# A change to a kernel

A Trainium2 kernel in Tile for eight cores. Each change is traced through the code before it is run; then its result is given, and at the end why.

## The inputs

From the reference program:

~~~python
D_MODEL = 1024
BATCH = 1
SEQ = 512
DEPTH = 1
CTX_LEN = 256
GRID_W = 64
ATTN_HEADS = 8
ATTN_KV_HEADS = 2
ATTN_GROUP = ATTN_HEADS // ATTN_KV_HEADS
HEAD_DIM = 128
ROPE_AXIS_DIM = HEAD_DIM // 2
ROPE_THETA = 10000.0
Q_BLOCK = 128
GDN_HEADS = 8
GDN_DK = 128
GDN_DV = 128
GDN_CHUNK = 64
SHORT_CONV = 3
D_FF = 2816
FFN_CONV = 3
NORM_EPS = 1e-6
ATTN_Q_W = ATTN_HEADS * HEAD_DIM
ATTN_KV_W = ATTN_KV_HEADS * HEAD_DIM
GDN_QK_W = GDN_HEADS * GDN_DK
GDN_V_W = GDN_HEADS * GDN_DV
GDN_CONV_W = 2 * GDN_QK_W + GDN_V_W
IN_SPLITS = (ATTN_KV_W, ATTN_KV_W, GDN_CONV_W, 2 * GDN_HEADS, 2 * GDN_HEADS, ATTN_Q_W, GDN_V_W, 2 * D_MODEL)
CTX_COLS = 2 * ATTN_KV_W + GDN_CONV_W + 4 * GDN_HEADS
IN_COLS = CTX_COLS + ATTN_Q_W + GDN_V_W + 2 * D_MODEL
kernel_name = 'hybrid_gqa_gdn_convffn_prefix_block'
_drawn_inputs = setup_float32
def setup_float32(seed: int = 0) -> dict:
    key = jax.random.key(0)
    ks = jax.random.split(key, 22)
    f32 = jnp.float32
    def dense(k, shape, fan_in, s=1.0):
        return s * (fan_in ** -0.5) * jax.random.normal(k, shape, f32)
    dt = jnp.exp(jax.random.uniform(ks[10], (DEPTH, 2, GDN_HEADS), f32,
                                    minval=math.log(1e-3), maxval=math.log(1e-1)))
    return {
        'x': jax.random.normal(ks[0], (BATCH, SEQ, D_MODEL), f32),
        'c': jax.random.normal(ks[1], (BATCH, D_MODEL), f32),
        'ctx': jax.random.normal(ks[2], (BATCH, CTX_LEN, D_MODEL), f32),
        'c_ctx': jax.random.normal(ks[3], (D_MODEL,), f32),
        'w_mod': dense(ks[4], (DEPTH, D_MODEL, 6 * D_MODEL), D_MODEL, 0.5),
        'b_mod': 0.02 * jax.random.normal(ks[5], (DEPTH, 6 * D_MODEL), f32),
        'w_in': dense(ks[6], (DEPTH, D_MODEL, IN_COLS), D_MODEL),
        'q_norm_w': 1.0 + 0.05 * jax.random.normal(ks[7], (DEPTH, HEAD_DIM), f32),
        'k_norm_w': 1.0 + 0.05 * jax.random.normal(ks[8], (DEPTH, HEAD_DIM), f32),
        'conv_qkv_w': dense(ks[9], (DEPTH, SHORT_CONV, GDN_CONV_W), SHORT_CONV),
        'a_log': jnp.log(jax.random.uniform(ks[11], (DEPTH, 2, GDN_HEADS), f32, minval=1.0, maxval=16.0)),
        'dt_bias': dt + jnp.log(-jnp.expm1(-dt)),
        'gdn_norm_w': 1.0 + 0.05 * jax.random.normal(ks[12], (DEPTH, GDN_DV), f32),
        'w_pa': dense(ks[13], (DEPTH, ATTN_Q_W, D_MODEL), ATTN_Q_W),
        'w_pd': dense(ks[14], (DEPTH, GDN_V_W, D_MODEL), GDN_V_W),
        'w_out': dense(ks[15], (DEPTH, D_MODEL, D_MODEL), D_MODEL),
        'w_up': dense(ks[16], (DEPTH, D_MODEL, 2 * D_FF), D_MODEL),
        'ffn_conv_w': dense(ks[17], (DEPTH, FFN_CONV, 2 * D_FF), FFN_CONV),
        'ffn_conv_b': 0.02 * jax.random.normal(ks[18], (DEPTH, 2 * D_FF), f32),
        'w_down': dense(ks[19], (DEPTH, D_FF, D_MODEL), D_FF),
        'final_norm_w': 1.0 + 0.05 * jax.random.normal(ks[20], (D_MODEL,), f32),
    }
def setup_float32(seed=0):
    import zlib
    import numpy as np
    out = dict(_drawn_inputs(seed))
    spreads = {}
    factors = {'ctx': 5.821,
     'c_ctx': 3.131,
     'b_mod': 2.933,
     'q_norm_w': 8.0,
     'k_norm_w': 8.0,
     'gdn_norm_w': 8.0,
     'ffn_conv_b': 8.0}
    for name, (base, spread) in spreads.items():
        noise = np.random.default_rng([zlib.crc32(name.encode()), seed]).standard_normal(out[name].shape)
        drawn = base * np.exp(spread * noise) if base else spread * noise
        out[name] = jnp.asarray(drawn.astype(out[name].dtype))
    for name, factor in factors.items():
        out[name] = (out[name] * factor).astype(out[name].dtype)
    return out
def setup_inputs():
    return {k: jnp.asarray(v).astype(jnp.bfloat16) for k, v in setup_float32(0).items()}
~~~

## The kernel

This version passes the check below. Parts that the changes do not touch are left out, as marked.

~~~python
import numpy as np
import ml_dtypes
import concourse.bass as bass
from concourse import mybir
BF = mybir.dt.bfloat16
F32 = mybir.dt.float32
ALU = mybir.AluOpType
ACTF = mybir.ActivationFunctionType
AX = mybir.AxisListType
GROUPS = [list(range(8))]
EPS = 1e-6
ARENA = 206 * 1024
def input_shard_spec():
    r = ("core_a", "core_b", "hbm")
    return {
        "a_log": (None, None, r),
        "dt_bias": (None, None, r),
        "w_down": (None, r, None),
    }
def _consts():
    i = np.arange(128)
    ident = np.eye(128)
    tri_f = (i[:, None] <= i[None, :]).astype(np.float64)
    tri_b = (i[:, None] >= i[None, :]).astype(np.float64)
    str_f = (i[:, None] > i[None, :]).astype(np.float64)
    str_b = (i[:, None] < i[None, :]).astype(np.float64)
    ones = np.ones((128, 128))
    blocks = [ident, ones, tri_f, tri_b, str_f, str_b]
    for d in range(2):
        col = (i % 2) == d
        tgt = i + (1 if d == 0 else -1)
        blocks.append(ident - ((i[None, :] == tgt[:, None]) & col[:, None]))
    for d in range(2):
        for lv in range(1, 7):
            b = 1 << lv
            cols = i[((i // b) % 2) == d]
            tgt = (cols // b) + (1 if d == 0 else -1)
            blocks.append((i[:, None] == cols[None, :]).astype(np.float64) - ((i[:, None] // b) == tgt[None, :]))
    cb = np.concatenate(blocks, axis=1).astype(ml_dtypes.bfloat16)
    pair = ((i[:, None] % 32) == (i[None, :] % 32)).astype(np.float32)
    n = 512
    rows = n // 64
    rid = np.repeat(np.arange(rows, dtype=np.float32), 64)
    cid = np.tile(np.arange(64, dtype=np.float32), rows)
    inv = (np.float32(10000.0) ** (-np.arange(0, 64, 2, dtype=np.float32) / np.float32(64))).astype(np.float32)
    ang = np.stack([rid[:, None] * inv, cid[:, None] * inv], axis=1)
    cos, sin = np.cos(ang), np.sin(ang)
    C = np.stack([cos, cos], axis=2).reshape(n, 128)
    S = np.stack([-sin, sin], axis=2).reshape(n, 128)
    C = C.reshape(4, 128, 128).transpose(1, 0, 2).reshape(128, 512)
    S = S.reshape(4, 128, 128).transpose(1, 0, 2).reshape(128, 512)
    cf = np.concatenate([pair, C, S], axis=1).astype(np.float32)
    return cb, cf
class Arena:
    def __init__(self, pool, size):
        self.pool, self.size, self.used, self.peak, self.where = pool, size, [], 0, {}
    def reserve(self, off, n, a, b):
        self.used.append((off, n, a, b, "reserved"))
    def tile(self, shape, dt, name, a, b, at=None, forced=False):
        n = int(np.prod(shape[1:])) * (4 if dt == F32 else 2)
        n = (n + 31) // 32 * 32
        busy = sorted((o, o + m) for o, m, x, y, _ in self.used if not (y < a or x > b))
        off = 0
        if at is not None:
            off = at
            assert forced or all(hi <= off or off + n <= lo for lo, hi in busy), (name, off, n)
        for lo, hi in busy if at is None else ():
            if off + n <= lo:
                break
            off = max(off, hi)
        assert off + n <= self.size, (name, n, off, a, b)
        self.used.append((off, n, a, b, name))
        self.peak = max(self.peak, off + n)
        self.where[name] = off
        return self.pool.tile(list(shape), dt, name=name, offset=off)
def kernel(tc, ins, outs):
    nc = tc.nc
    cb_np, cf_np = _consts()
    cb_d = nc.inline_tensor(cb_np, name="cbconst")
    cf_d = nc.inline_tensor(cf_np, name="cfconst")
    eye_d = nc.inline_tensor(np.eye(8).astype(ml_dtypes.bfloat16), name="eyeconst")
    x = ins["x"][0]
    ctx = ins["ctx"][0]
    w_in = ins["w_in"][0]
    w_mod = ins["w_mod"][0]
    w_up = ins["w_up"][0]
    out = outs[0][0]
    A = nc.scalar
    V = nc.vector
    G = nc.gpsimd
    S = nc.sync
    PE = nc.tensor
    pid = S.partition_id()
    vpid = V.partition_id()
    from contextlib import ExitStack
    with ExitStack() as es:
        sb = es.enter_context(tc.sbuf_pool(name="sb", bufs=1))
        es_p = ExitStack()
        PP = {}
        def pools():
            PP["s"] = es_p.enter_context(tc.psum_pool(name="ps", bufs=5))
            PP["f"] = es_p.enter_context(tc.psum_pool(name="pf", bufs=3))
# ... lines 103 to 105 left out
        def T(name, shape, dt=BF, st=None, to=None, at=None, forced=False):
            return ar.tile(shape, dt, name, st, st if to is None else to, at, forced)
        NOSYNC = mybir.DependencyInfo(mybir.DependencyClass.NoSync, mybir.DependencyReason.DATA)
        phase = {"pre": None, "cur": []}
        def table(name, after=None):
            pre = A.preload_act_table_set(name)
            if after is not None:
                tc.add_manual_dep(pre.ins, after.ins.name, NOSYNC, reason="act table order")
            for i_ in phase["cur"]:
                tc.add_manual_dep(pre.ins, i_.ins.name, NOSYNC, reason="act table order")
            phase["pre"], phase["cur"] = pre, [pre]
        def act(*a, **k):
            i_ = A.activation(*a, **k)
            tc.add_manual_dep(i_.ins, phase["pre"].ins.name, NOSYNC, reason="act table order")
            phase["cur"].append(i_)
            return i_
        SILU_SET, LNEXP, EXPT = "silu_and_others", "natural_log_exp_and_others", "exp_and_others"
        epsc = {}
        def eps_col(v):
            return epsc[v][:]
        def rpow(out_, in_):
            n = in_.shape[1]
            return G.tensor_tensor(out_, in_, eps_col(-0.5)[0:in_.shape[0]].to_broadcast([in_.shape[0], n]), ALU.pow)
        def chain(*ins_):
            for a_, b_ in zip(ins_, ins_[1:]):
                tc.add_manual_dep(b_.ins, a_.ins.name, NOSYNC, reason="engine order")
        def rsqrt(out_, in_, scale, eps, st):
            src = T(f"rsq{nc.next_id()}", [128, in_.shape[1]], F32, st, st + 1)
            return V.tensor_scalar(src[:], in_, scale, eps, ALU.mult, ALU.add), rpow(out_, src[:])
        def sigmoid_tile(out_, in_, tmp):
            act(tmp, in_, ACTF.Exp, scale=-1.0)
            act(tmp, tmp, ACTF.Ln, bias=eps_col(1.0))
            act(out_, tmp, ACTF.Exp, scale=-1.0)
        def PS(shape=(128, 512), dt=F32):
            return PP["s"].tile(list(shape), dt, name="psg", tag="psg")
        def PF(shape=(128, 512), dt=F32):
            return PP["f"].tile(list(shape), dt, name="psf", tag="psf")
        def warm(n, rhs, after):
            junk = PS()
            prev = after
            for _ in range(n):
                i_ = PE.matmul(junk[:, 0:rhs.shape[1]], ident, rhs, start=True, stop=True)
                chain(prev, i_)
                prev = i_
            return i_
        def a2a(dst, src, stream):
            with tc.collective(replica_groups=GROUPS, shared_outs=[dst], sems=1, stream=stream) as cc:
                (rv,) = cc.sems
                inc = cc.remote_dma_broadcast_einops(dst, src, remote_sem=rv, rearrange="R p S f -> S p R f")
                cc.wait_inc(rv, inc, acquire=[dst])
        def ag(dst, src, stream):
            with tc.collective(replica_groups=GROUPS, shared_outs=[dst], sems=1, stream=stream) as cc:
                (rv,) = cc.sems
                inc = cc.remote_dma_broadcast_einops(dst, src, remote_sem=rv, repeat="R p f -> S p R f")
                cc.wait_inc(rv, inc, acquire=[dst])
        rowsc = T("rowsc", [16, 128], BF, 0)
        A.dma_start(out=rowsc[0:8, :], in_=ins["c"][0].rearrange("(a f) -> a f", f=128))
        A.dma_start(out=rowsc[8:16, :], in_=ins["c_ctx"][:].rearrange("(a f) -> a f", f=128))
        cb = T("cb", [128, 256], BF, 0, 9)
        A.dma_start(out=cb[:], in_=cb_d[:, 0:256])
        xt = [T(f"xt{i}", [128, 1024], BF, 0) for i in range(6)]
        XORD = [2, 3, 4, 5, 0, 1]
        def xload(i):
            S.dma_start(out=xt[i][:], in_=ctx[128 * i:128 * i + 128, :] if i < 2 else x[128 * i - 256:128 * i - 128, :])
        for i in XORD[:2]:
            xload(i)
        wm1 = T("wm1", [128, 8, 256], BF, 0)
        S.dma_start(out=wm1[:], in_=w_mod[:, bass.ds(pid * 256, 256)].rearrange("(k p) c -> p k c", p=128))
        rowsb = T("rowsb", [48, 128], BF, 0)
        S.dma_start(out=rowsb[:], in_=ins["b_mod"][0].rearrange("(a f) -> a f", f=128))
        rowsw = T("rowsw", [9, 128], BF, 0)
        for j in range(3):
            S.dma_start(out=rowsw[3 * j:3 * j + 3, :],
                        in_=ins["conv_qkv_w"][0][:, bass.ds(pid * 128 + 1024 * j, 128)])
        for i in XORD[2:]:
            xload(i)
        def wload(name, off, to):
            t = T(name, [128, 8, 128], BF, 0, to)
            i_ = S.dma_start(out=t[:], in_=w_in[:, bass.ds(off, 128)].rearrange("(k p) c -> p k c", p=128))
            if name != "wgk":
                held(i_)
            return t
        wgk = wload("wgk", pid * 128 + 1536, 1)
        hold = []
        def held(i_):
            if hold:
                tc.add_manual_dep(i_.ins, hold[0].ins.name, NOSYNC, reason="load order")
            else:
                hold.append(i_)
            return i_
        wdb32 = T("wdb32", [128, 8, 32], BF, 0, 1)
        held(S.dma_start(out=wdb32[:], in_=w_in[:, 3584:3616].rearrange("(k p) c -> p k c", p=128)))
        oneh = T("oneh", [128, 8], BF, 0, 1)
        held(S.dma_start(out=oneh[:], in_=eye_d[bass.ds(pid, 1), :].partition_broadcast(128)))
        al = T("al", [128, 2], BF, 0, 2)
        held(S.dma_start(out=al[:], in_=ins["a_log"][0].rearrange("a b -> (a b)").partition_broadcast(128)))
        dtb = T("dtb", [128, 2], BF, 0, 2)
        held(S.dma_start(out=dtb[:], in_=ins["dt_bias"][0].rearrange("a b -> (a b)").partition_broadcast(128)))
        wgv = wload("wgv", pid * 128 + 2560, 1)
        cm = T("cm", [128, cb_np.shape[1] - 256], BF, 0, 4)
        held(S.dma_start(out=cm[:], in_=cb_d[:, 256:cb_np.shape[1]]))
        wgq = wload("wgq", pid * 128 + 512, 4)
        wz = wload("wz", pid * 128 + 4640, 4)
        kvh = pid // 4
        waq = wload("waq", pid * 128 + 3616, 4)
        wak = wload("wak", kvh * 128, 4)
        wav = wload("wav", kvh * 128 + 256, 4)
        pairt = T("pairt", [128, 128], F32, 0, 9)
        held(S.dma_start(out=pairt[:], in_=cf_d[:, 0:128]))
        ctabt = T("ctabt", [128, 512], F32, 0, 4)
        held(S.dma_start(out=ctabt[:], in_=cf_d[:, 128:640]))
        stabt = T("stabt", [128, 512], F32, 0, 4)
        held(S.dma_start(out=stabt[:], in_=cf_d[:, 640:1152]))
        qw = T("qw", [128, 128], BF, 0, 4)
        held(S.dma_start(out=qw[:], in_=ins["q_norm_w"][0].partition_broadcast(128)))
        kw = T("kw", [128, 128], BF, 0, 4)
        held(S.dma_start(out=kw[:], in_=ins["k_norm_w"][0].partition_broadcast(128)))
        gnw = T("gnw", [128, 128], BF, 0, 4)
        held(S.dma_start(out=gnw[:], in_=ins["gdn_norm_w"][0].partition_broadcast(128)))
        xs = T("xs", [64, 1024], BF, 0, 4)
        held(S.dma_start(out=xs[:], in_=x[bass.ds(pid * 64, 64), :]))
        wm2 = T("wm2", [128, 8, 512], BF, 0, 5)
        held(S.dma_start(out=wm2[:], in_=w_mod[:, bass.ds(pid * 512 + 2048, 512)].rearrange("(k p) c -> p k c", p=128)))
        rows2 = T("rows2", [8, 352], BF, 0, 6)
        FT = [(0, 128), (128, 128), (256, 96)]
        for gv in range(2):
            held(S.dma_start(out=rows2[4 * gv:4 * gv + 3, :], in_=ins["ffn_conv_w"][0][:, bass.ds(pid * 352 + 2816 * gv, 352)]))
            held(S.dma_start(out=rows2[4 * gv + 3:4 * gv + 4, :], in_=ins["ffn_conv_b"][0:1, bass.ds(pid * 352 + 2816 * gv, 352)]))
        fwb = T("fwb", [128, 256], BF, 0, 9)
        for h in range(4):
            held(S.dma_start(out=fwb[32 * h:32 * h + 32, :],
                        in_=ins["final_norm_w"][256 * h:256 * h + 256].partition_broadcast(32)))
        def bigload(name, src, a, b, at=None):
            t = T(name, [128, 8, 1024], BF, a, b, at)
            held(S.dma_start(out=t[:], in_=src.rearrange("(k p) c -> p k c", p=128)))
            return t
        ident = cb[:, 0:128]
        ones = cb[:, 128:256]
        tri = [cm[:, 0:128], cm[:, 128:256]]
        strict = [cm[:, 256:384], cm[:, 384:512]]
        mask0 = [cm[:, 512:640], cm[:, 640:768]]
        def lvmask(d, lv):
            o = 768 + (d * 6 + lv - 1) * 64
            return cm[:, o:o + 64]
        pair = pairt[:]
        ctab = ctabt[:]
        stab = stabt[:]
        for v in (EPS, 1.0, 128 * EPS, -0.5):
            t = T(f"eps{len(epsc)}", [128, 1], F32, 0, 9)
            V.memset(t[:], v)
# ... lines 256 to 261 left out
        for t, n in ((xkl, 512), (xvl, 512), (xql, 512), (xkc, 256), (xvc, 256)):
            G.memset(t[:, 0:1], 0.0)
            G.memset(t[:, n + 1:n + 2], 0.0)
        def transp(out_ap, in_ap):
            return PE.transpose(out_ap, in_ap, ident)
        table(LNEXP)
# ... lines 268 to 283 left out
        SYNC = mybir.DependencyInfo(mybir.DependencyClass.Sync, mybir.DependencyReason.DATA)
        tc.add_manual_dep(hold[0].ins, m1s_w.ins.name, SYNC, reason="the modulation gather goes first")
# ... lines 286 to 304 left out
        for n_, i in enumerate(XORD):
# ... lines 306 to 333 left out
        hT = T("hT", [128, 8, 768], BF, 0, 4)
# ... lines 335 to 364 left out
        def proj_col(w, tok0, n, P=PS):
            t = P((128, n))
            for k in range(8):
                PE.matmul(t[:], w[:, k, :], hT[:, k, tok0:tok0 + n], start=(k == 0), stop=(k == 7))
            return t
# ... lines 370 to 380 left out
        for i_ in (V.tensor_copy(dtf[:], dtb[:]), V.tensor_copy(alf[:], al[:])):
            tc.add_manual_dep(i_.ins, ht_w.ins.name, NOSYNC, reason="after the modulation")
# ... lines 383 to 396 left out
        HALF = [[0, 1, 2], [3, 4, 5]]
        table(EXPT)
        def conv_tok(xl, xc, j0, chunks, P=PS):
            t = P((128, len(chunks), 128))
            for n_, c in enumerate(chunks):
                src, o = (xc, c * 128) if c < 2 else (xl, (c - 2) * 128)
                for j in range(3):
                    PE.matmul(t[:, n_, :], src[:, o + j:o + j + 128], dg[:, j0 + j, :], start=(j == 0), stop=(j == 2))
            return t
# ... lines 406 to 414 left out
        tnh = T("tnh", [128, 6, 128], F32, 1)
        def silu_conv(dst, xl, xc, j0, chunks, P=PS):
            y = conv_tok(xl, xc, j0, chunks, P)
            a, b = chunks[0], chunks[-1] + 1
            act(tnh[:, a:b, :], y[:], ACTF.Tanh)
            V.scalar_tensor_tensor(dst[:, a:b, :], tnh[:, a:b, :], 1.0, y[:], ALU.add, ALU.mult)
# ... lines 421 to 437 left out
        HALF = [[0, 1, 2], [3, 4, 5]]
# ... lines 439 to 465 left out
        STR = [(0, 0), (1, 0), (0, 3), (1, 3)]
        def half(ap, lv, sel):
            return ap.rearrange("p (m two b) -> p m two b", two=2, b=1 << lv)[:, :, sel, :]
        def halfu(ap, lv, sel):
            return ap.rearrange("p u (m two b) -> p u m two b", two=2, b=1 << lv)[:, :, :, sel, :]
        TB = [T(f"TB{s}", [128, 2, 3, 128], BF, 2, 4) for s in range(4)]
        Tm = [TB[s][:, 0, :, :] for s in range(4)]
        TT = [TB[s][:, 1, :, :] for s in range(4)]
        def TTc(d, c):
            return TT[d + 2 * (c // 3)][:, c % 3, :]
        def both(s, lv, sc):
            ap = TB[s][:]
            b = 1 << lv
            return bass.AP(ap.tensor, ap.offset + sc * b,
                           [list(ap.ap[0]), [384 + (1 - 2 * sc) * b, 2], [2 * b, 192 // b], [1, b]])
        ATI = [T(f"ATI{s}", [128, 3, 128], BF, 2, 3) for s in range(4)]
# ... lines 482 to 491 left out
        Q = [PS((128, 2, 3, 64)) for s in range(4)]
# ... lines 493 to 536 left out
        g_v2 = G.tensor_tensor(v2[:], vv[:], nk[:].unsqueeze(2).to_broadcast([128, 6, 128]), ALU.mult)
# ... lines 538 to 564 left out
        UW = [T(f"UW{d}", [128, 6, 256], BF, 4, 5) for d in range(2)]
        ORD = [[0, 1, 2, 3, 4, 5], [1, 0, 5, 4, 3, 2]]
        for pr in range(3):
            for d in range(2):
# ... lines 569 to 573 left out
                for n_, c in enumerate(cs):
                    if d == 0 and pr < 2:
                        V.tensor_scalar(UW[d][:, c, :], xp[:, n_, :], brk[:, d, c:c + 1], None, ALU.mult)
                    else:
                        A.mul(UW[d][:, c, :], xp[:, n_, :], brk[:, d, c:c + 1])
        MT = [T(f"MT{d}", [128, 6, 128], BF, 4) for d in range(2)]
        st = [[None] * 6 for _ in range(2)]
        mps = []
        for d in range(2):
            mp = PS((128, 4, 128))
            mps.append(mp)
            for n_ in range(4):
                c = ORD[d][1 + n_]
                PE.matmul(mp[:, n_, :], UW[d][:, c, 128:256], kd[d][:, c, :], start=True, stop=True)
        for n_ in range(4):
            for d in range(2):
                c = ORD[d][1 + n_]
                V.scalar_tensor_tensor(MT[d][:, c, :], ident, gl[:, d, c:c + 1], mps[d][:, n_, :], ALU.mult, ALU.subtract)
        for step in range(5):
            for d in range(2):
                c = ORD[d][step]
                sp_ = PS((128, 128))
                PE.matmul(sp_[:], kd[d][:, c, :], UW[d][:, c, 0:128], start=True, stop=(step == 0))
                if step > 0:
                    PE.matmul(sp_[:], MT[d][:, c, :], st[d][step][:], start=False, stop=True)
                s_new = T(f"st{d}_{step + 1}", [128, 128], BF, 4, 5)
                A.copy(s_new[:], sp_[:])
                st[d][step + 1] = s_new
        Qp = [T(f"Qp{d}", [128, 512], BF, 4, 5) for d in range(2)]
        for d in range(2):
            qp = PS()
            for l in range(4):
                PE.matmul(qp[:, 128 * l:128 * l + 128], UW[d][:, 2 + l, 128:256], pT[d][:, 128 * l:128 * l + 128], start=True, stop=True)
            V.tensor_tensor(Qp[d][:], qE[d][:], qp[:], ALU.subtract)
        def proj_tok(w, i, po):
            for k in range(8):
                PE.matmul(po, hT[:, k, 128 * i:128 * i + 128], w[:, k, :], start=(k == 0), stop=(k == 7))
        wgate = [bigload(f"wgate{g}", w_in[:, 5664 + 1024 * g:6688 + 1024 * g], 1, 4 + g) for g in range(2)]
        wpa = bigload("wpa", ins["w_pa"][0], 3, 6)
        wpd = bigload("wpd", ins["w_pd"][0], 4, 6)
        fa = T("fa", [128, 4, 128], F32, 3, 5)
        fb = T("fb", [128, 4, 128], F32, 3, 5)
        fc = T("fc", [128, 4, 128], F32, 3, 5)
        flat = lambda t: t[:].rearrange("p a b -> p (a b)")
        def rope(xn, a_, b_, o_):
            g_ = G.tensor_tensor(a_[:], xn[:], ctab.rearrange("p (l f) -> p l f", l=4), ALU.mult)
            for h in range(2):
                V.tensor_tensor(b_[:].rearrange("p l (a h f) -> p (l a) h f", a=2, h=2)[:, :, h, :],
                                xn[:].rearrange("p l (a h f) -> p (l a) h f", a=2, h=2)[:, :, 1 - h, :],
                                stab.rearrange("p (l a h f) -> p (l a) h f", l=4, a=2, h=2)[:, :, h, :], ALU.mult)
            V.tensor_tensor(o_[:], a_[:], b_[:], ALU.add)
            return g_
        def raw_gain(po, n, dst, w, ss):
            V.tensor_tensor(dst[:], po[:], w[:].unsqueeze(1).to_broadcast([128, n, 128]), ALU.mult)
            for a in range(n):
                A.activation(sqa[:, 0:128], po[:, a, :], ACTF.Square, accum_out=ss[:, a:a + 1])
        kps = PF((128, 4, 128))
        for l in range(4):
            proj_tok(wak, 2 + l, kps[:, l, :])
        kn = T("kn", [128, 4, 128], F32, 3, 5)
        kss = T("akss", [128, 6], F32, 3, 5)
        rkk = T("akr", [128, 6], F32, 3, 5)
        raw_gain(kps, 4, kn, kw, kss[:, 2:6])
        g_rope = rope(kn, fa, fc, kn)
        av = T("av", [128, 6, 128], BF, 3, 5)
        for g in range(2):
            vp = PF((128, 3, 128))
            for n_ in range(3):
                proj_tok(wav, 3 * g + n_, vp[:, n_, :])
            A.copy(av[:, 3 * g:3 * g + 3, :], vp[:])
        kcp = PF((128, 2, 128))
        for l in range(2):
            proj_tok(wak, l, kcp[:, l, :])
        knc = T("knc", [128, 2, 128], F32, 3, 5)
        raw_gain(kcp, 2, knc, kw, kss[:, 0:2])
        _, g_rkk = rsqrt(rkk[:], kss[:], 1.0 / 128, EPS, 3)
        kr = T("ako", [128, 6, 128], BF, 3, 5)
        for a in range(6):
            A.mul(kr[:, a, :], knc[:, a, :] if a < 2 else kn[:, a - 2, :], rkk[:, a:a + 1])
        qpz = PF((128, 4, 128))
        for l in range(4):
            proj_tok(waq, 2 + l, qpz[:, l, :])
        qss2 = T("aqss", [128, 4], F32, 3, 5)
        nrq = T("nrq", [128, 4], F32, 3, 5)
        rq = T("rq", [128, 4], F32, 3, 5)
        raw_gain(qpz, 4, fb, qw, qss2)
        qr = T("aqo", [128, 4, 128], BF, 3, 5)
        g_ropq = rope(fb, fa, fc, qr)
        _, g_rq = rsqrt(rq[:], qss2[:], 1.0, 128 * EPS, 3)
        V.tensor_scalar(nrq[:], rq[:], -1.0, None, ALU.mult)
        chain(g_rope, g_rkk, g_ropq, g_v2)
        fz = T("fz", [128, 4, 128], F32, 3, 5)
        gz = T("gz", [128, 4, 128], BF, 3, 6)
        zp = PF((128, 4, 128))
        for l in range(4):
            proj_tok(wz, 2 + l, zp[:, l, :])
        act(fz[:], zp[:], ACTF.Tanh, scale=0.5)
        V.scalar_tensor_tensor(fz[:], fz[:], 1.0, zp[:], ALU.add, ALU.mult)
        G.tensor_tensor(gz[:], fz[:], gnw[:].unsqueeze(1).to_broadcast([128, 4, 128]), ALU.mult)
        akT = T("akT", [128, 6, 128], BF, 3, 5)
        tp = PF((128, 6, 128), BF)
        for l in range(6):
            transp(tp[:, l, :], kr[:, l, :])
        V.tensor_copy(akT[:], tp[:])
        tp = PF((128, 4, 128), BF)
        for l in range(4):
            transp(tp[:, l, :], qr[:, l, :])
        aqT = T("aqT", [128, 4, 128], BF, 3, 5)
        V.tensor_copy(aqT[:], tp[:])
        tp = PF((128, 8, 64), BF)
        for k in range(8):
            xs_mm = PE.transpose(tp[:, k, :], xs[:, 128 * k:128 * k + 128], ident[0:64, 0:64])
        xsT = T("xsT", [128, 8, 64], BF, 3, 6)
        V.tensor_copy(xsT[:], tp[:])
        hsT = T("hsT", [128, 8, 64], BF, 3, 5)
        V.tensor_copy(hsT[:], hT[:, :, bass.ds(vpid * 64 + 256, 64)])
        def merge_mm(po, m0, n, w, rhs, o=0):
            for m in range(n):
                for k in range(8):
                    i_ = PE.matmul(po[:, m + o, :], w[:, k, 128 * (m0 + m):128 * (m0 + m) + 128], rhs[:, k, :],
                                   start=(k == 0), stop=(k == 7))
            return i_
        g0p = PF((128, 8, 64))
        merge_mm(g0p, 0, 8, wgate[0], hsT)
        gt0 = T("gt0", [128, 8, 64], F32, 3, 6)
        g0_w = act(gt0[:], g0p[:], ACTF.Tanh, scale=0.5)
        PTt = T("PTt", [128, 6, 512], BF, 5)
        akf = akT[:].rearrange("p c f -> p (c f)")
        es_p.close()
        es_a = ExitStack()
        p2 = es_a.enter_context(tc.psum_pool(name="p2", bufs=2))
        p1 = es_a.enter_context(tc.psum_pool(name="p1", bufs=3))
        pc_ = es_a.enter_context(tc.psum_pool(name="pc", bufs=1))
        def P1(shape, dt=F32):
            return p1.tile(list(shape), dt, name="p1", tag="p1")
        gt_ = [gt0]
        def gate(g, t):
            gt = T(f"gt{g}", [128, 8, 64], F32, 3, 6)
            av_o.append(act(gt[:], t[:], ACTF.Tanh, scale=0.5))
            gt_.append(gt)
# ... lines 714 to 718 left out
        aoT = T("aoT", [128, 512], BF, 5)
        rb = T("rb", [128, 512], F32, 5)
        dv, av_o, pe = [], [], []
        ts = [slice(128 * l, 128 * l + 128) for l in range(4)]
        col = lambda l, j: smx[:, 4 * l + j:4 * l + j + 1]
        scp = [None] * 4
        def rbp(l):
            return scp[2 + l % 2][:, l // 2, 384:512]
        def scores(l):
            sc_ = p2.tile([128, 2, 512], F32, name="p2", tag="p2")
            scp[l] = sc_
            for g in range(2):
                pe.append(PE.matmul(sc_[:, g, 0:384], aqT[:, l, :], akf[:, 384 * g:384 * g + 384], start=True, stop=True))
            dv.append(V.tensor_reduce(col(l, 0), sc_[:, :, 0:384], AX.XY, ALU.max))
            dv.append(V.tensor_scalar(col(l, 1), col(l, 0), nrq[:, l:l + 1], None, ALU.mult))
            av_o.append(act(pms[l][:].rearrange("p (g f) -> p g f", g=2), sc_[:, :, 0:384], ACTF.Exp,
                            bias=col(l, 1), scale=rq[:, l:l + 1], accum_out=col(l, 2)))
        def turned(l):
            tp = P1((128, 6, 128), BF)
            for c in range(6):
                pe.append(PE.transpose(tp[:, c, :], pms[l][:, 128 * c:128 * c + 128], ident))
            return tp
        def inverse(l):
            dv.append(V.reciprocal(col(l, 3), col(l, 2)))
            G.tensor_tensor(dgf[:, l, :], ident, col(l, 3).to_broadcast([128, 128]), ALU.mult)
        def spread(l):
            pe.append(PE.matmul(rbp(l), onef[:], dgf[:, l, :], start=True, stop=True))
        def values(l):
            for c in range(6):
                pe.append(PE.matmul(aop[:, ts[l]], av[:, c, :], PTt[:, c, ts[l]], start=(c == 0), stop=(c == 5)))
        def result(l, eng, lst):
            lst.append(eng(rb[:, ts[l]], rbp(l)))
            dv.append(V.tensor_tensor(aoT[:, ts[l]], aop[:, ts[l]], rb[:, ts[l]], ALU.mult))
        scores(0)
        scores(1)
        op = pc_.tile([128, 4, 128], F32, name="pco", tag="pco")
        for l in range(4):
            c = 2 + l
            for d in range(2):
                op_mm = PE.matmul(op[:, l, :], pT[d][:, 128 * l:128 * l + 128], UW[d][:, c, 0:128], start=(d == 0), stop=False)
            for d in range(2):
                op_mm = PE.matmul(op[:, l, :], Qp[d][:, 128 * l:128 * l + 128], st[d][ORD[d].index(c)][:], start=False, stop=(d == 1))
        pe.append(op_mm)
        sso = T("sso", [128, 4], F32, 4, 5)
        fo = T("fo", [128, 4], F32, 4, 5)
        for l in range(4):
            av_o.append(A.activation(sqa[:, 0:128], op[:, l, :], ACTF.Square, accum_out=sso[:, l:l + 1]))
        g1p = P1((128, 8, 64))
        pe.append(merge_mm(g1p, 0, 4, wgate[1], hsT))
        inverse(0)
        scores(2)
        x_ = av_o.pop()
        tp0 = turned(0)
        av_o.append(A.copy(PTt[:, :, ts[0]], tp0[:]))
        av_o.append(x_)
        inverse(1)
        dv.append(V.tensor_tensor(fo[:], sso[:], e3[:], ALU.add))
        dv.append(V.tensor_scalar(fo[:], fo[:], 4.0 / 128, None, ALU.mult))
        rpow(fo[:], fo[:])
        scores(3)
        tp1 = turned(1)
        dv.append(V.tensor_copy(PTt[:, :, ts[1]], tp1[:]))
        pe.append(merge_mm(g1p, 4, 4, wgate[1], hsT, 4))
        inverse(2)
        m2_ps = P1((128, 4))
        for j in range(4):
            for k in range(8):
                pe.append(PE.matmul(m2_ps[:, j:j + 1], wm2[:, k, 128 * j:128 * j + 128], cT[:, k:k + 1], start=(k == 0), stop=(k == 7)))
        m2s = T("m2s", [128, 4], F32, 3, 5)
        m2s_w = V.tensor_copy(m2s[:], m2_ps[:])
        dv.append(m2s_w)
        m2a = T("m2a", [128, 8, 4], F32, 3, 5)
        ag(m2a[:], m2s[:], "m2")
        go = T("go", [128, 4, 128], BF, 4, 5)
        for l in range(4):
            dv.append(V.scalar_tensor_tensor(go[:, l, :], op[:, l, :], fo[:, l:l + 1], gz[:, l, :], ALU.mult, ALU.mult))
        aop = pc_.tile([128, 512], F32, name="pco", tag="pco")
        tp2 = turned(2)
        dv.append(V.tensor_copy(PTt[:, :, ts[2]], tp2[:]))
        inverse(3)
        tp3 = turned(3)
        av_o.append(A.copy(PTt[:, 0:3, ts[3]], tp3[:, 0:3, :]))
        dv.append(V.tensor_copy(PTt[:, 3:6, ts[3]], tp3[:, 3:6, :]))
        values(0)
        values(1)
        spread(0)
        spread(2)
        spread(1)
        values(2)
        spread(3)
        values(3)
        tp = P1((128, 4, 128), BF)
        for l in range(4):
            pe.append(transp(tp[:, l, :], go[:, l, :]))
        goT = T("goT", [128, 512], BF, 4, 5)
        goT_w = V.tensor_copy(goT[:], tp[:].rearrange("p a b -> p (a b)"))
        dv.append(goT_w)
        gall = T("gall", [128, 8, 64], BF, 4, 6, ar.where["Y0"], True)
        a2a(gall[:], goT[:].rearrange("p (s f) -> p s f", s=8), "gdn")
        rbv = rb[:].rearrange("p (j e f) -> p e j f", j=2, e=2)
        for e_ in range(2):
            av_o.append(A.copy(rbv[:, e_], scp[2 + e_][:, :, 384:512]))
        dv.append(V.tensor_tensor(aoT[:], aop[:], rb[:], ALU.mult))
        gate(1, g1p)
        ao_w = dv[-1]
        pt_w = av_o[-1]
        chain(*dv)
        chain(*av_o)
        chain(*pe)
        wo = T("wo", [128, 8, 1024], BF, 5, 6, ar.where["wgate0"])
        wo_l = S.dma_start(out=wo[:], in_=ins["w_out"][0].rearrange("(k p) c -> p k c", p=128))
        tc.add_manual_dep(wo_l.ins, g0_w.ins.name, SYNC, reason="the gather goes first")
        wup = []
        for gv in range(2):
            t = T(f"wup{gv}", [128, 8, 352], BF, 6, 7, ar.where["wgate1"] + 5632 * gv)
            wu_l = S.dma_start(out=t[:], in_=w_up[:, bass.ds(pid * 352 + 2816 * gv, 352)].rearrange("(k p) c -> p k c", p=128))
            wup.append(t)
            tc.add_manual_dep(wu_l.ins, ao_w.ins.name, SYNC, reason="the exchange goes first")
        wdn = T("wdn", [128, 3, 1024], BF, 5, 8)
        wd = ins["w_down"][0]
        wdn_l = S.dma_start(out=wdn[:, 0:2, :], in_=wd[0:256, :].rearrange("(k p) c -> p k c", p=128))
        S.dma_start(out=wdn[0:96, 2, :], in_=wd[256:352, :])
        mod2 = T("mod2", [128, 32], F32, 3, 8)
        V.tensor_tensor(mod2[:], m2a[:].rearrange("p r j -> p (r j)"), smT[:, 16:48], ALU.add)
        V.tensor_scalar(mod2[:, 16:24], mod2[:, 16:24], 1.0, None, ALU.add)
        V.tensor_scalar(mod2[:, 0:8], mod2[:, 0:8], 0.5, None, ALU.mult)
        es_a.close()
        pools()
        aall = T("aall", [128, 8, 64], BF, 3, 6)
        a2a(aall[:], aoT[:].rearrange("p (s f) -> p s f", s=8), "att")
        ydp = PS((128, 8, 64))
        merge_mm(ydp, 0, 8, wpd, gall)
        yd = T("yd", [128, 8, 64], F32, 5, 6)
        V.scalar_tensor_tensor(yd[:], gt_[1][:], 1.0, ydp[:], ALU.add, ALU.mult)
        ya = T("ya", [128, 8, 64], F32, 5, 6)
        for g in range(2):
            yap = PF((128, 4, 64))
            mm = merge_mm(yap, 4 * g, 4, wpa, aall)
            V.scalar_tensor_tensor(ya[:, 4 * g:4 * g + 4, :], gt_[0][:, 4 * g:4 * g + 4, :], 1.0, yap[:], ALU.add, ALU.mult)
        yy = T("yy", [128, 8, 64], BF, 6)
        for g in range(2):
            V.tensor_tensor(yy[:, 4 * g:4 * g + 4, :], yd[:, 4 * g:4 * g + 4, :], ya[:, 4 * g:4 * g + 4, :], ALU.add)
        table(LNEXP, pt_w)
        x1 = T("x1", [128, 8, 64], F32, 6)
        x1q = T("x1q", [128, 8, 64], BF, 6)
        for g in range(2):
            wop = PS((128, 4, 64))
            merge_mm(wop, 4 * g, 4, wo, yy)
            for n_ in range(4):
                m = 4 * g + n_
                V.scalar_tensor_tensor(x1[:, m, :], wop[:, n_, :], mod2[:, m:m + 1], xsT[:, m, :], ALU.mult, ALU.add)
            A.activation(x1q[:, 4 * g:4 * g + 4, :], x1[:, 4 * g:4 * g + 4, :], ACTF.Square)
        ssp = PS((128, 64))
        for m in range(8):
            ss_mm = PE.matmul(ssp[:], ones, x1q[:, m, :], start=(m == 0), stop=(m == 7))
        rr = T("rr", [128, 64], F32, 6)
        act(rr[:], ssp[:], ACTF.Ln, scale=1.0 / 1024, bias=eps_col(EPS))
        act(rr[:], rr[:], ACTF.Exp, scale=-0.5)
        xr = T("xr", [128, 8, 64], F32, 6)
# ... lines 878 to 880 left out
        for g in range(2):
            V.tensor_tensor(xr[:, 4 * g:4 * g + 4, :], x1[:, 4 * g:4 * g + 4, :], rr[:].unsqueeze(1).to_broadcast([128, 4, 64]), ALU.mult)
            for m in range(4 * g, 4 * g + 4):
                if m % 2 == 0:
                    V.tensor_scalar(h2s[:, m, :], xr[:, m, :], mod2[:, 16 + m:17 + m], mod2[:, 8 + m:9 + m], ALU.mult, ALU.add)
                else:
                    act(h2s[:, m, :], xr[:, m, :], ACTF.Identity, bias=mod2[:, 8 + m:9 + m], scale=mod2[:, 16 + m:17 + m])
        for pc in range(2):
            x1v = x1[:, :, 32 * pc:32 * pc + 32].rearrange("p (a b) t -> p b a t", b=2)
            V.tensor_copy(x1h[:, pc], x1v)
            V.tensor_tensor(x1l[:, pc], x1v, x1h[:, pc], ALU.subtract)
        h2 = [T(f"h2{g}", [128, 8, 256], BF, 4, 7, ar.where["Y0"] + 1024 + 4096 * g, True) for g in range(2)]
        for g in range(2):
            ag(h2[g][:], h2s[:, 4 * g:4 * g + 4, :].rearrange("p k t -> p (k t)"), f"h2{g}")
# ... lines 895 to 926 left out
        dst = []
# ... lines 928 to 968 left out
~~~

## The check

Each version is built for the chip and then run in the instruction-level simulator with its race detector on. The run must end, and the outputs must be finite and agree with the reference within bounds. A version can fail by a data race, a semaphore race, a deadlock, NaN or inf, wrong values, a read of memory that it has not written, or a refusal by the build. The simulator fills memory that was never written with NaN and refuses most reads of bytes that still belong to an earlier tile. Tile gives a tile its slot at its first write; tiles of one tag take their slots in the order in which the code first writes them, while other ready work may be reordered; a deadlock over slots is found when the kernel is built. The race detector takes semaphore waits and drains, with what follows from them, as order. Queue order serves between TensorE's matmuls and transposes, except in the row-tile case below; on another engine it does not order a compute instruction's write after an earlier compute instruction's read, whatever the distance. It also counts as data races, when nothing orders them, two engines on one PSUM bank and 32-partition quadrant, reads included; two matmuls from different row tiles of one tiling mode into one bank and quadrant; and two Pool instructions in which different Q7 cores both read or both write the same 16 partitions, the cores being counted from each operand's start partition. A wait on an engine's compute instruction covers its earlier compute instructions. Most reads of SBUF or PSUM bytes last written under another tensor's name are refused, padding included.

## Change 1, to the kernel above

~~~diff
--- before.py
+++ after.py
@@ -49,8 +49,10 @@
     S = np.stack([-sin, sin], axis=2).reshape(n, 128)
     C = C.reshape(4, 128, 128).transpose(1, 0, 2).reshape(128, 512)
     S = S.reshape(4, 128, 128).transpose(1, 0, 2).reshape(128, 512)
+    kt = np.concatenate([np.stack([cos, cos], axis=2).reshape(n, 128), np.stack([-sin, sin], axis=2).reshape(n, 128)], axis=1)
+    kt = np.concatenate([np.tile(np.concatenate([np.ones(128), np.zeros(128)]), (256, 1)), kt], axis=0).astype(np.float32)
     cf = np.concatenate([pair, C, S], axis=1).astype(np.float32)
-    return cb, cf
+    return cb, cf, kt
 class Arena:
     def __init__(self, pool, size):
         self.pool, self.size, self.used, self.peak, self.where = pool, size, [], 0, {}
@@ -75,7 +77,8 @@
         return self.pool.tile(list(shape), dt, name=name, offset=off)
 def kernel(tc, ins, outs):
     nc = tc.nc
-    cb_np, cf_np = _consts()
+    cb_np, cf_np, kt_np = _consts()
+    kt_d = nc.inline_tensor(kt_np, name="ktconst")
     cb_d = nc.inline_tensor(cb_np, name="cbconst")
     cf_d = nc.inline_tensor(cf_np, name="cfconst")
     eye_d = nc.inline_tensor(np.eye(8).astype(ml_dtypes.bfloat16), name="eyeconst")
@@ -206,10 +209,11 @@
         held(S.dma_start(out=cm[:], in_=cb_d[:, 256:cb_np.shape[1]]))
         wgq = wload("wgq", pid * 128 + 512, 4)
         wz = wload("wz", pid * 128 + 4640, 4)
-        kvh = pid // 4
         waq = wload("waq", pid * 128 + 3616, 4)
-        wak = wload("wak", kvh * 128, 4)
-        wav = wload("wav", kvh * 128 + 256, 4)
+        wkv = T("wkv", [128, 8, 512], BF, 0, 3)
+        held(S.dma_start(out=wkv[:], in_=w_in[:, 0:512].rearrange("(k p) c -> p k c", p=128)))
+        ktab = T("ktab", [128, 256], F32, 0, 4)
+        held(S.dma_start(out=ktab[:], in_=kt_d[bass.ds(((pid * 6) // 8) * 128, 128), :]))
         pairt = T("pairt", [128, 128], F32, 0, 9)
         held(S.dma_start(out=pairt[:], in_=cf_d[:, 0:128]))
         ctabt = T("ctabt", [128, 512], F32, 0, 4)
@@ -624,32 +628,39 @@
             V.tensor_tensor(o_[:], a_[:], b_[:], ALU.add)
             return g_
         def raw_gain(po, n, dst, w, ss):
-            V.tensor_tensor(dst[:], po[:], w[:].unsqueeze(1).to_broadcast([128, n, 128]), ALU.mult)
+            V.tensor_tensor(dst[:], po if po.shape[1] == 2 else po[:], w[:].unsqueeze(1).to_broadcast([128, n, 128]), ALU.mult)
             for a in range(n):
                 A.activation(sqa[:, 0:128], po[:, a, :], ACTF.Square, accum_out=ss[:, a:a + 1])
-        kps = PF((128, 4, 128))
-        for l in range(4):
-            proj_tok(wak, 2 + l, kps[:, l, :])
-        kn = T("kn", [128, 4, 128], F32, 3, 5)
-        kss = T("akss", [128, 6], F32, 3, 5)
-        rkk = T("akr", [128, 6], F32, 3, 5)
-        raw_gain(kps, 4, kn, kw, kss[:, 2:6])
-        g_rope = rope(kn, fa, fc, kn)
-        av = T("av", [128, 6, 128], BF, 3, 5)
+        hkv = T("hkv", [128, 8, 128], BF, 3, 4)
+        V.tensor_copy(hkv[:], hT[:, :, bass.ds(((vpid * 6) // 8) * 128, 128)])
+        kvp = PF((128, 4, 128))
+        for k in range(8):
+            PE.matmul(kvp[:].rearrange("p a f -> p (a f)"), hkv[:, k, :], wkv[:, k, :], start=(k == 0), stop=(k == 7))
+        kvs = T("kvs", [128, 8, 2, 128], BF, 3, 4)
+        kvall = T("kvall", [128, 8, 256], BF, 3, 5)
+        kn = T("kn", [128, 2, 128], F32, 3, 4)
+        kss = T("akss", [128, 2], F32, 3, 4)
+        rkk = T("akr", [128, 2], F32, 3, 4)
+        raw_gain(kvp[:, 0:2, :], 2, kn, kw, kss)
         for g in range(2):
-            vp = PF((128, 3, 128))
-            for n_ in range(3):
-                proj_tok(wav, 3 * g + n_, vp[:, n_, :])
-            A.copy(av[:, 3 * g:3 * g + 3, :], vp[:])
-        kcp = PF((128, 2, 128))
+            A.copy(kvs[:, 4 * g:4 * g + 4, 1, :], kvp[:, 2 + g, :].unsqueeze(1).to_broadcast([128, 4, 128]))
+        _, g_rkk = rsqrt(rkk[:], kss[:], 1.0 / 128, EPS, 3)
+        g_rope = G.tensor_tensor(fa[:, 0:2, :], kn[:], ktab[:, 0:128].unsqueeze(1).to_broadcast([128, 2, 128]), ALU.mult)
+        for h in range(2):
+            for l in range(2):
+                V.tensor_tensor(fc[:, l, :].rearrange("p (a h f) -> p a h f", a=2, h=2)[:, :, h, :],
+                                kn[:, l, :].rearrange("p (a h f) -> p a h f", a=2, h=2)[:, :, 1 - h, :],
+                                ktab[:, 128:256].rearrange("p (a h f) -> p a h f", a=2, h=2)[:, :, h, :], ALU.mult)
+        V.tensor_tensor(kn[:], fa[:, 0:2, :], fc[:, 0:2, :], ALU.add)
+        kr = T("ako", [128, 2, 128], BF, 3, 4)
+        for a in range(2):
+            A.mul(kr[:, a, :], kn[:, a, :], rkk[:, a:a + 1])
+        tp = PF((128, 2, 128), BF)
         for l in range(2):
-            proj_tok(wak, l, kcp[:, l, :])
-        knc = T("knc", [128, 2, 128], F32, 3, 5)
-        raw_gain(kcp, 2, knc, kw, kss[:, 0:2])
-        _, g_rkk = rsqrt(rkk[:], kss[:], 1.0 / 128, EPS, 3)
-        kr = T("ako", [128, 6, 128], BF, 3, 5)
-        for a in range(6):
-            A.mul(kr[:, a, :], knc[:, a, :] if a < 2 else kn[:, a - 2, :], rkk[:, a:a + 1])
+            transp(tp[:, l, :], kr[:, l, :])
+        for g in range(2):
+            V.tensor_copy(kvs[:, 4 * g:4 * g + 4, 0, :], tp[:, g, :].unsqueeze(1).to_broadcast([128, 4, 128]))
+        a2a(kvall[:], kvs[:].rearrange("p s w f -> p s (w f)"), "kv")
         qpz = PF((128, 4, 128))
         for l in range(4):
             proj_tok(waq, 2 + l, qpz[:, l, :])
@@ -661,7 +672,7 @@
         g_ropq = rope(fb, fa, fc, qr)
         _, g_rq = rsqrt(rq[:], qss2[:], 1.0, 128 * EPS, 3)
         V.tensor_scalar(nrq[:], rq[:], -1.0, None, ALU.mult)
-        chain(g_rope, g_rkk, g_ropq, g_v2)
+        chain(g_rkk, g_rope, g_ropq, g_v2)
         fz = T("fz", [128, 4, 128], F32, 3, 5)
         gz = T("gz", [128, 4, 128], BF, 3, 6)
         zp = PF((128, 4, 128))
@@ -670,11 +681,6 @@
         act(fz[:], zp[:], ACTF.Tanh, scale=0.5)
         V.scalar_tensor_tensor(fz[:], fz[:], 1.0, zp[:], ALU.add, ALU.mult)
         G.tensor_tensor(gz[:], fz[:], gnw[:].unsqueeze(1).to_broadcast([128, 4, 128]), ALU.mult)
-        akT = T("akT", [128, 6, 128], BF, 3, 5)
-        tp = PF((128, 6, 128), BF)
-        for l in range(6):
-            transp(tp[:, l, :], kr[:, l, :])
-        V.tensor_copy(akT[:], tp[:])
         tp = PF((128, 4, 128), BF)
         for l in range(4):
             transp(tp[:, l, :], qr[:, l, :])
@@ -698,7 +704,6 @@
         gt0 = T("gt0", [128, 8, 64], F32, 3, 6)
         g0_w = act(gt0[:], g0p[:], ACTF.Tanh, scale=0.5)
         PTt = T("PTt", [128, 6, 512], BF, 5)
-        akf = akT[:].rearrange("p c f -> p (c f)")
         es_p.close()
         es_a = ExitStack()
         p2 = es_a.enter_context(tc.psum_pool(name="p2", bufs=2))
@@ -728,7 +733,7 @@
             sc_ = p2.tile([128, 2, 512], F32, name="p2", tag="p2")
             scp[l] = sc_
             for g in range(2):
-                pe.append(PE.matmul(sc_[:, g, 0:384], aqT[:, l, :], akf[:, 384 * g:384 * g + 384], start=True, stop=True))
+                pe.append(PE.matmul(sc_[:, g, 0:384].rearrange("p (c f) -> p c f", c=3), aqT[:, l, :], kvall[:, 4 * g + 1:4 * g + 4, 0:128], start=True, stop=True))
             dv.append(V.tensor_reduce(col(l, 0), sc_[:, :, 0:384], AX.XY, ALU.max))
             dv.append(V.tensor_scalar(col(l, 1), col(l, 0), nrq[:, l:l + 1], None, ALU.mult))
             av_o.append(act(pms[l][:].rearrange("p (g f) -> p g f", g=2), sc_[:, :, 0:384], ACTF.Exp,
@@ -745,7 +750,7 @@
             pe.append(PE.matmul(rbp(l), onef[:], dgf[:, l, :], start=True, stop=True))
         def values(l):
             for c in range(6):
-                pe.append(PE.matmul(aop[:, ts[l]], av[:, c, :], PTt[:, c, ts[l]], start=(c == 0), stop=(c == 5)))
+                pe.append(PE.matmul(aop[:, ts[l]], kvall[:, c + 1 + c // 3, 128:256], PTt[:, c, ts[l]], start=(c == 0), stop=(c == 5)))
         def result(l, eng, lst):
             lst.append(eng(rb[:, ts[l]], rbp(l)))
             dv.append(V.tensor_tensor(aoT[:, ts[l]], aop[:, ts[l]], rb[:, ts[l]], ALU.mult))
@@ -796,17 +801,10 @@
         tp2 = turned(2)
         dv.append(V.tensor_copy(PTt[:, :, ts[2]], tp2[:]))
         inverse(3)
+        gate(1, g1p)
         tp3 = turned(3)
         av_o.append(A.copy(PTt[:, 0:3, ts[3]], tp3[:, 0:3, :]))
         dv.append(V.tensor_copy(PTt[:, 3:6, ts[3]], tp3[:, 3:6, :]))
-        values(0)
-        values(1)
-        spread(0)
-        spread(2)
-        spread(1)
-        values(2)
-        spread(3)
-        values(3)
         tp = P1((128, 4, 128), BF)
         for l in range(4):
             pe.append(transp(tp[:, l, :], go[:, l, :]))
@@ -815,11 +813,18 @@
         dv.append(goT_w)
         gall = T("gall", [128, 8, 64], BF, 4, 6, ar.where["Y0"], True)
         a2a(gall[:], goT[:].rearrange("p (s f) -> p s f", s=8), "gdn")
+        spread(0)
+        spread(2)
+        values(0)
+        values(1)
+        spread(1)
+        values(2)
+        spread(3)
+        values(3)
         rbv = rb[:].rearrange("p (j e f) -> p e j f", j=2, e=2)
         for e_ in range(2):
             av_o.append(A.copy(rbv[:, e_], scp[2 + e_][:, :, 384:512]))
         dv.append(V.tensor_tensor(aoT[:], aop[:], rb[:], ALU.mult))
-        gate(1, g1p)
         ao_w = dv[-1]
         pt_w = av_o[-1]
         chain(*dv)
@@ -844,7 +849,7 @@
         V.tensor_scalar(mod2[:, 0:8], mod2[:, 0:8], 0.5, None, ALU.mult)
         es_a.close()
         pools()
-        aall = T("aall", [128, 8, 64], BF, 3, 6)
+        aall = T("aall", [128, 8, 64], BF, 5, 6)
         a2a(aall[:], aoT[:].rearrange("p (s f) -> p s f", s=8), "att")
         ydp = PS((128, 8, 64))
         merge_mm(ydp, 0, 8, wpd, gall)
~~~

### Trace

1. The diff, in order.
- `_consts` also returns `kt`; `kernel` unpacks three values and adds inline tensor `ktconst`.
- `wak`, `wav` and `kvh` go. `wkv` [128,8,512] BF (stages 0 to 3) and `ktab` [128,256] F32 (0 to 4) come, both loaded on S.
- `raw_gain` takes a slice when `po.shape[1] == 2`.
- Each core projects one token chunk for both KV heads: `hkv`, `kvp` (tag psf), `kvs`, `kvall`, and an exchange on stream "kv".
- The Pool chain puts `g_rkk` before `g_rope`.
- `akT` and `akf` go; `scores` and `values` read `kvall`.
- `gate(1, g1p)` moves ahead of `turned(3)`; spreads and values move behind the "gdn" exchange.
- `aall` lives 5 to 6 instead of 3 to 6.

2. Does the table have the right rows? `cos` is [512,2,32]; stacked on axis 2 and reshaped it is [512,128]. Joined with the sine half it is [512,256]. The tile of ones and zeros is [256,256], so `kt` is [768,256]. Context rows get cosine 1 and sine 0, which leaves `kn` unrotated, as `knc` was. Rows 256 on carry the latent angles, and `hT` also has context in 0..255, since the old code used `2 + l` for latents.

3. Which chunk does each core take? `(pid*6)//8` for 0..7 gives 0,0,1,2,3,3,4,5. The last slice is 640..768, inside both `hT` and `kt`. V uses `vpid` and S uses `pid`, each its own engine's value.

4. Do the readers choose the right senders? `a2a` places sender R at `dst[:, R, :]`. Chunks 0,1,2 are in slots 1,2,3 and chunks 3,4,5 in 5,6,7. `kvall[:, 4*g+1:4*g+4, 0:128]` reads 1..3 and 5..7. In `values`, `c + 1 + c // 3` gives 1,2,3,5,6,7. Slots 0 and 4 are duplicates and nobody reads them. The order is right.

5. Which head reaches which core? `wkv` columns 0:256 are K heads 0 and 1, and 256:512 are V heads 0 and 1. `kvs[:, 4*g:4*g+4, 1, :]` takes `kvp[:, 2+g, :]` and the other half takes `tp[:, g, :]`. Destinations 0..3 get head 0 and 4..7 head 1, the old `pid // 4`. All 8×2 blocks of `kvs` are written before the send reads them. K is transposed, with head dim on partitions, as `akT` was; V has tokens on partitions, as `av` had.

6. Operand legality. `kvp` is 512 fp32 columns, exactly one bank, which the Trainium skill's PSUM page gives as the limit per matmul. The moving operand is [128,512] bf16. The score output is three runs of 128 contiguous columns, 384 in one bank. Pool instructions touch only `kn`, `ktab`, `fa`, `rkk` and other SBUF tiles, all from partition 0. V's `fc` products have both SBUF inputs at partition 0 and two PSUM inputs nowhere.

7. Is `kn` overwritten while it is still read? Two reader sets exist: Pool's `g_rope` and four V products. The final add on V reads both `fa` and `fc`, so it waits for Pool's write and for the last `fc` product; a wait on that product covers V's earlier ones. The in-place write is ordered by its own inputs.

8. Can `wkv` lose its bytes early? It ends at stage 3, yet `UW`, `MT`, `Qp` (stage 4) and the `wpd` load (4 to 6) stand above the `kvp` matmuls in the text, so they may be given its bytes. Such a first write must wait for the release of `wkv`, which depends on all its accessors, `kvp` included. Is there a cycle? `kvp` needs `hkv`, the load and a psf slot. `chain(g_rkk, g_rope, g_ropq, g_v2)` already runs the K path before `g_v2`, on which the UW products appear to rest. Were `xp` a psf tile, the unchanged part of that chain (`g_ropq` before `g_v2`) would close a loop through the `qpz` slot in the passing kernel, so psf is not gated by `UW`. The `wpd` load on S follows the `wkv` load, so S does not block either. The producer of `xp` is left out; the printed lines show no cycle.

9. New Pool order: `g_rkk` needs `kss` only, and `g_rope` needs `kn` and `ktab`. Neither needs the other, so the swap is harmless. `kr` waits for both through `kn` and `rkk`.

10. P1 slots (3): `g1p`, `tp0`, `tp1`, `m2_ps`, `tp2`, `tp3`, the `go` transposes. `m2_ps` can take the slot of `tp0`, `tp2` that of `tp1`, and `tp3` that of `m2_ps` or `g1p`. The gate's ACT reads `g1p` after its second half, which is earlier in `pe` than `m2_ps`. In `av_o` the order is exp3, gate, copy of `tp3`; the gate waits on nothing later. The early release loosens the pool.

11. `aop` takes the slot of `op`. `values(0)` waits for the four `go` products and the Squares; the `go` transposes now precede it in `pe`, and `goT_w` follows the `tp3` copy in `dv`. No link points backward.

12. Spreads ahead of values: `spread(0)` and `spread(2)` write columns 384:512 of `scp[2]`, banks 0 and 1, after exp2 has read them; `spread(1)` and `spread(3)` write `scp[3]`. The copies to `rb` read after all four. `start=True` clears bits, not data, and each group is a single matmul. `dgf` is written by `inverse(0..3)`, all earlier.

13. `pt_w` is now the second `rb` copy, while the gate's ACT remains in `phase["cur"]`. `table(LNEXP, pt_w)` therefore still follows every Tanh and Exp.

14. Space. At stage 4 the K/V tiles were 4096 + 1536 + 1536 + 2048 + 1024 + 1536 + 1024 (`aall`), or 12800 bytes plus statistics; now 2048 + 4096 + 4096 + 1024 + 512 + 1024 (`ktab`), also 12800. Stage 5 falls. Stage 3 grows by about 8 KiB through `wkv`; its total cannot be formed, since many tiles are left out.

15. Fixed offsets. `wo` and `wup` assert free bytes at the old places of the gates; `gall` and `h2` are forced over `Y0`. `gt1` is now placed before `gall`, so it avoids that region only if `Y0` lives into stage 3 or later. The lines that place `Y0` are left out; no printed line shows an overlap. `aall` is placed after `gall` and so avoids it; if it shares bytes with `h2`, its last read comes before `h2s` can be made.

16. Weighing. Values, indices, PSUM slots and chains all close. What remains is unseen placement, of which a refusal by the arena would be met first. The riskiest new access is the read of `wkv` after later-stage tiles in the text, closed by `chain(g_rkk, g_rope, g_ropq, g_v2)` and the release on all accessors. The forecast is a pass.

Verdict before the run: it passes the check (chance of passing: 73 in 100).

### Result

The version passed the check.

## Why change 1 passed

A near version deadlocked:

~~~text
concourse.bass_interp.DeadlockException: Deadlock detected!
Tile hkv_1147 (needed by I-1148, InstTensorCopy from kernel.py::635) is waiting for a slot of tag 'offset=165664 bytes=2048 bufs=1 align_bytes=32' of pool 'sb' (bufs=1); live tiles on the bytes of that tag's free slots: wpd_1142.
Tile wdn_1644 (needed by I-1645, InstDMACopy from kernel.py::844) is waiting for a slot of tag 'offset=24384 bytes=6144 bufs=1 align_bytes=32' of pool 'sb' (bufs=1); live tiles on the bytes of that tag's free slots: waq_150, wz_148.
If tiles on the same bytes must be live at the same time, give one of them other bytes, for example with offset= or a larger ring window.
[cut]
~~~

From that version to this one:

~~~diff
--- before.py
+++ after.py
@@ -213,5 +213,5 @@
         wkv = T("wkv", [128, 8, 512], BF, 0, 3)
         held(S.dma_start(out=wkv[:], in_=w_in[:, 0:512].rearrange("(k p) c -> p k c", p=128)))
-        ktab = T("ktab", [128, 256], F32, 0, 3)
+        ktab = T("ktab", [128, 256], F32, 0, 4)
         held(S.dma_start(out=ktab[:], in_=kt_d[bass.ds(((pid * 6) // 8) * 128, 128), :]))
         pairt = T("pairt", [128, 128], F32, 0, 9)
@@ -632,5 +632,5 @@
             for a in range(n):
                 A.activation(sqa[:, 0:128], po[:, a, :], ACTF.Square, accum_out=ss[:, a:a + 1])
-        hkv = T("hkv", [128, 8, 128], BF, 3)
+        hkv = T("hkv", [128, 8, 128], BF, 3, 4)
         V.tensor_copy(hkv[:], hT[:, :, bass.ds(((vpid * 6) // 8) * 128, 128)])
         kvp = PF((128, 4, 128))
@@ -639,7 +639,7 @@
         kvs = T("kvs", [128, 8, 2, 128], BF, 3, 4)
         kvall = T("kvall", [128, 8, 256], BF, 3, 5)
-        kn = T("kn", [128, 2, 128], F32, 3)
-        kss = T("akss", [128, 2], F32, 3)
-        rkk = T("akr", [128, 2], F32, 3)
+        kn = T("kn", [128, 2, 128], F32, 3, 4)
+        kss = T("akss", [128, 2], F32, 3, 4)
+        rkk = T("akr", [128, 2], F32, 3, 4)
         raw_gain(kvp[:, 0:2, :], 2, kn, kw, kss)
         for g in range(2):
@@ -653,5 +653,5 @@
                                 ktab[:, 128:256].rearrange("p (a h f) -> p a h f", a=2, h=2)[:, :, h, :], ALU.mult)
         V.tensor_tensor(kn[:], fa[:, 0:2, :], fc[:, 0:2, :], ALU.add)
-        kr = T("ako", [128, 2, 128], BF, 3)
+        kr = T("ako", [128, 2, 128], BF, 3, 4)
         for a in range(2):
             A.mul(kr[:, a, :], kn[:, a, :], rkk[:, a:a + 1])
@@ -850,5 +850,5 @@
         es_a.close()
         pools()
-        aall = T("aall", [128, 8, 64], BF, 3, 6)
+        aall = T("aall", [128, 8, 64], BF, 5, 6)
         a2a(aall[:], aoT[:].rearrange("p (s f) -> p s f", s=8), "att")
         ydp = PS((128, 8, 64))
~~~

The easiest place to break is the lifetime of the new key/value tiles. `wpd = bigload("wpd", ins["w_pd"][0], 4, 6)` stands above `hkv` in the text. `Arena.tile` may give two tiles the same bytes when their stages do not meet. The tile first written later then waits for the other's release, and that comes only after its last reader.

This version has `hkv = T("hkv", [128, 8, 128], BF, 3, 4)`. Stage 4 meets `wpd`'s 4 to 6, so the arena must keep them apart. `kn`, `kss`, `rkk` and `kr` also end at 4.

In the near version `hkv` was stage 3 only. Its message says `hkv_1147`, 2048 bytes at offset 165664, waits while `wpd_1142` is live. The reader of `wpd` is `merge_mm(ydp, 0, 8, wpd, gall)`. `gall` needs `goT`, whose copy `goT_w` is chained in `dv` behind the reductions in `scores`. The scores need `kvall`, hence `kvs`, `kvp` and `hkv`, so the wait closes on itself.

The wait of `wdn_1644` on `waq_150` and `wz_148` is likely a consequence, since their projections follow `kvp`. The slot rule comes from the message and the check's text, the shared bytes from the message, and the rule that stages decide the placement from the code. Tile stopped the build, so nothing reached a chip.

The trace in hindsight. The outcome was reached on an incomplete cause. Step 8 saw the right hazard, tiles of a later stage called earlier in the text, but tested only `wkv`. The tile the near run names is `hkv`, and step 16 gives `wkv` as the riskiest access. The chain cited there does not keep `hkv` off `wpd`'s bytes; its stage range does.

False: step 12, "The copies to `rb` read after all four". Each copy reads one tile: the first needs spreads 0 and 2, the second 1 and 3.

The slots and chunks in steps 3 and 4 and both 12800-byte sums in step 14 recount correctly. Step 8 guessed where `xp` lies and what feeds it; step 15 rested on the unseen `Y0`, and its "only if" is too strong, since `Arena.tile` takes the first gap that fits and `gt1` may land elsewhere whatever the range of `Y0`. The pass settles the placement and build doubts of steps 8, 14 and 15.

To carry over. When an arena places tiles by stage and a new tile is called below a tile of a later stage, compare their stage ranges: disjoint ranges may share bytes, and if they do, the build deadlocks when the last reader of the tile written first depends on the new one.
